# A change to a kernel

A Trainium2 kernel in Tile. Each change is traced through the code before it is run; then its result is given, and at the end why.

## The inputs

From the reference program:

~~~python
D_MODEL = 1024
BATCH = 1
SEQ = 1024
DEPTH = 1
ATT_HEADS = 8
ATT_KV_HEADS = 2
ATT_HEAD_DIM = 64
ATT_GROUP = ATT_HEADS // ATT_KV_HEADS
ATT_Q_DIM = ATT_HEADS * ATT_HEAD_DIM
ATT_KV_DIM = ATT_KV_HEADS * ATT_HEAD_DIM
WINDOW = 128
ATT_BLOCK = 128
ROPE_DIM = ATT_HEAD_DIM // 4
ROPE_THETA = 500000.0
GLA_HEADS = 4
GLA_KEY_DIM = D_MODEL // 2
GLA_VAL_DIM = D_MODEL
GLA_DK = GLA_KEY_DIM // GLA_HEADS
GLA_DV = GLA_VAL_DIM // GLA_HEADS
GLA_GATE_RANK = 16
GLA_GATE_NORM = 16.0
GLA_CHUNK = 64
N_EXPERTS = 16
EXPERT_FF = D_MODEL
CAPACITY_FACTOR = 2
PLE_DIM = 256
EPS = 1e-6
IN_SIZES = (ATT_Q_DIM, ATT_KV_DIM, ATT_KV_DIM,
            GLA_KEY_DIM, GLA_KEY_DIM, GLA_VAL_DIM, GLA_VAL_DIM,
            GLA_GATE_RANK, GLA_GATE_RANK, D_MODEL, D_MODEL)
IN_DIM = ATT_Q_DIM + 2 * ATT_KV_DIM + 2 * GLA_KEY_DIM + 2 * GLA_VAL_DIM + 2 * GLA_GATE_RANK + 2 * D_MODEL
kernel_name = "hybrid_swa_gla_ecmoe_block"
_drawn_inputs = setup_inputs
def setup_inputs(seed: int = 0) -> dict:
    key = jax.random.key(seed)
    ks = jax.random.split(key, 32)
    f32 = jnp.float32
    L, D = DEPTH, D_MODEL
    def w(k, shape, fan_in):
        return jax.random.normal(k, shape, f32) * (fan_in ** -0.5)
    def gain(k, shape):
        return 1.0 + 0.1 * jax.random.normal(k, shape, f32)
    x = jax.random.normal(ks[0], (BATCH, SEQ, D), f32)
    p = jax.random.normal(ks[1], (L, BATCH, SEQ, PLE_DIM), f32)
    offsets = jax.random.randint(ks[2], (BATCH, 1), 0, 1024, dtype=jnp.int32)
    positions = jnp.arange(SEQ, dtype=jnp.int32)[None, :] + offsets
    return {
        "x": x,
        "p": p,
        "positions": positions,
        "norm_mix": gain(ks[3], (L, D)),
        "w_in": w(ks[4], (L, D, IN_DIM), D),
        "gla_gate_up_fwd": w(ks[5], (L, GLA_GATE_RANK, GLA_KEY_DIM), GLA_GATE_RANK),
        "gla_gate_bias_fwd": 1.0 + 0.5 * jax.random.normal(ks[6], (L, GLA_KEY_DIM), f32),
        "gla_gate_up_bwd": w(ks[7], (L, GLA_GATE_RANK, GLA_KEY_DIM), GLA_GATE_RANK),
        "gla_gate_bias_bwd": 1.0 + 0.5 * jax.random.normal(ks[8], (L, GLA_KEY_DIM), f32),
        "attn_sink": 0.5 * jax.random.normal(ks[9], (L, ATT_HEADS), f32),
        "gla_norm": gain(ks[10], (L, GLA_VAL_DIM)),
        "w_branch_attn": w(ks[11], (L, ATT_Q_DIM, D), ATT_Q_DIM),
        "w_branch_gla": w(ks[12], (L, GLA_VAL_DIM, D), GLA_VAL_DIM),
        "w_out": w(ks[13], (L, D, D), D),
        "norm_ffn": gain(ks[14], (L, D)),
        "w_router": w(ks[15], (L, D, N_EXPERTS), D),
        "w_exp_gate": w(ks[16], (L, N_EXPERTS, D, EXPERT_FF), D),
        "w_exp_up": w(ks[17], (L, N_EXPERTS, D, EXPERT_FF), D),
        "w_exp_down": w(ks[18], (L, N_EXPERTS, EXPERT_FF, D), EXPERT_FF),
        "norm_ple": gain(ks[19], (L, D)),
        "w_ple_gate": w(ks[20], (L, D, D), D),
        "w_ple": w(ks[21], (L, PLE_DIM, D), PLE_DIM),
        "norm_final": gain(ks[22], (D,)),
    }
def setup_inputs(seed=0):
    import zlib
    import numpy as np
    out = dict(_drawn_inputs(seed))
    spreads = {}
    factors = {'attn_sink': 8.0, 'norm_ple': 3.221}
    for name, (base, spread) in spreads.items():
        noise = np.random.default_rng([zlib.crc32(name.encode()), seed]).standard_normal(out[name].shape)
        drawn = base * np.exp(spread * noise) if base else spread * noise
        out[name] = __import__('jax').numpy.asarray(drawn.astype(out[name].dtype))
    for name, factor in factors.items():
        out[name] = (out[name] * factor).astype(out[name].dtype)
    return out
~~~

## The kernel

This version passes the check below. Parts that the changes do not touch are left out, as marked.

~~~python
import math
from contextlib import ExitStack, contextmanager
from functools import partial
import concourse.bass as bass
import concourse.tile as tile
from concourse import mybir
from concourse._compat import with_exitstack
F32 = mybir.dt.float32
F32R = mybir.dt.float32r
BF16 = mybir.dt.bfloat16
I32 = mybir.dt.int32
U8 = mybir.dt.uint8
# ... lines 13 to 16 left out
X = mybir.AxisListType.X
T = 1024
NT = 8
D = 1024
KC = 8
# ... lines 22 to 26 left out
SIZE = {F32: 4, F32R: 4, I32: 4, BF16: 2, U8: 1}
class Lines:
    def __init__(self, pool, behind=0):
        self.pool, self.behind = pool, behind
    def tile(self, shape, dt, behind=0, **kw):
        n = math.prod(shape[1:])
        if self.behind:
            at = behind // SIZE[dt]
            t = self.pool.tile([shape[0], n + self.behind // SIZE[dt]], dt, **kw)[:, at:at + n]
            return self.shaped(t, shape)
        per = 128 // SIZE[dt]
        if n % per == 0:
            return self.pool.tile(shape, dt, **kw)
        return self.shaped(self.pool.tile([shape[0], -(-n // per) * per], dt, **kw)[:, 0:n], shape)
# ... lines 41 to 46 left out
def lines(pool, behind=0):
    with pool as p:
        yield Lines(p, behind)
# ... lines 50 to 56 left out
):
# ... lines 58 to 64 left out
    def pool(name, bufs=1, side=None, space=None, behind=0):
        kw = {}
        if side:
            kw["side"] = side
        if space is not None:
            kw["space"] = space
        if space != DRAM:
            kw["reuse_waits"] = "tile"
        made = tc.tile_pool(name=name, bufs=bufs, **kw)
        return made if space is not None or name == "small" else lines(made, behind)
    ctx.enter_context(tc.tile_pool(name="edge", bufs=1, side="right")).tile([128, 24], F32, name="edge")
    const = ctx.enter_context(pool("const"))
    small = ctx.enter_context(pool("small", bufs=3))
    ctx.enter_context(tc.tile_pool(name="edge_small", bufs=1)).tile([128, EDGE_SMALL], F32, name="edge_small")
# ... lines 79 to 81 left out
    BUFS = {"mm": 2, "tr": 2, "a": 2, "b": 2}
    def bank(tag="mm"):
        return ps.tile([128, 512], F32, tag=tag, name="ps_" + tag, bufs=BUFS[tag])
    def bcast_row(ap1d, n):
        return bass.AP(tensor=ap1d.tensor, offset=ap1d.offset, ap=[[0, 128], [1, n]])
    in_order, behind = [False], [None]
    def on_pe(ins):
        if in_order[0]:
            if behind[0] is not None:
                tc.add_manual_dep(ins.ins, behind[0].name,
                                  mybir.DependencyInfo(mybir.DependencyClass.NoSync, mybir.DependencyReason.DATA),
                                  reason="program order")
            behind[0] = ins.ins
        return ins
    def matmul(*args, **kw):
        return on_pe(nc.tensor.matmul(*args, **kw))
    def turn(*args):
        return on_pe(nc.tensor.transpose(*args))
    def split(hi, lo, src, eng=nc.vector):
        return nc.scalar.copy(hi, src), eng.tensor_sub(lo, src, hi)
# ... lines 102 to 105 left out
    def rstd_of(ssum, n, n_col=1, sp=None, eng=nc.vector):
        sp = sp or small
        shape = [128, n_col]
        v = sp.tile(shape, F32, name=f"rs_v{n_col}")
        eng.tensor_scalar(v, ssum, 1.0 / n, EPS, op0=ALU.mult, op1=ALU.add)
# ... lines 111 to 113 left out
        eng.tensor_scalar(y.bitcast(I32), t.bitcast(I32), -1.0, float(0x5F3759DF), op0=ALU.mult, op1=ALU.add)
        for c in (-3.0, -12.0, None):
# ... lines 116 to 120 left out
            if c is not None:
                eng.scalar_tensor_tensor(y, t, c, y, op0=ALU.add, op1=ALU.mult)
            else:
                eng.tensor_scalar(t, t, -0.5 / 4096, 1.5 / 16, op0=ALU.mult, op1=ALU.add)
                eng.tensor_mul(y, y, t)
        return y
    ident = const.tile([128, 128], F32, name="ident")
    nc.gpsimd.memset(ident, 1.0)
    nc.gpsimd.affine_select(ident, ident, pattern=[[1, 128]], compare_op=ALU.is_equal,
# ... lines 130 to 135 left out
    aT_h = aT_pool.tile([128, KC, T], F32R, name="aT_h")
    aT_l = aT_pool.tile([128, KC, T], F32R, name="aT_l")
    sinkb = const.tile([128, 8], F32, name="sinkb")
    cols = const.tile([128, 40], F32, name="cols")
    gnorm, nfcol, plcol, posc = cols[:, 0:8], cols[:, 16:24], cols[:, 24:32], cols[:, 32:40]
# ... lines 141 to 143 left out
    def small_constants(tmpc, after, behind):
# ... lines 145 to 149 left out
        nc.scalar.dma_start(sinkb, bcast_row(sink, 8))
# ... lines 151 to 153 left out
        pt = bank("a")
        turn(pt[:, 0:32], gst, ident[0:32, 0:32])
        turn(pt[:, 32:40], posf, ident[0:8, 0:8])
        nc.vector.tensor_copy(cols, pt[:, 0:40])
# ... lines 158 to 160 left out
        with tc.issue_after(behind):
            nc.vector.tensor_copy(identb, ident)
            nc.vector.tensor_scalar(bmask, jp, 0.0, None, op0=ALU.is_lt)
            nc.vector.tensor_scalar(tri, jp, 0.0, None, op0=ALU.is_ge)
            nc.vector.tensor_scalar(nsink, sinkb, -1.0, None, op0=ALU.mult)
    cosT = const.tile([128, 8, 8], F32, name="cosT")
    sinT = const.tile([128, 8, 8], F32, name="sinT")
    iot = const.tile([128, 128], BF16, name="iot")
    nc.gpsimd.iota(iot, pattern=[[1, 128]], base=1, channel_multiplier=0, allow_small_or_imprecise_dtypes=True)
    tok = const.tile([128, NT, 2], BF16, name="tok")
    nc.gpsimd.iota(tok[:, :, 0], pattern=[[128, NT]], base=0, channel_multiplier=0, allow_small_or_imprecise_dtypes=True)
    nc.gpsimd.iota(tok[:, :, 1], pattern=[[0, NT]], base=0, channel_multiplier=1, allow_small_or_imprecise_dtypes=True)
    posT = const.tile([128, NT, NE], BF16, name="posT")
    TOK = 192
    whl = ctx.enter_context(pool("whl", bufs=4, behind=256))
    def piece(loads, kc=KC, n=256, hl=None, cuts=1, eng=nc.vector, behind=0):
        raw = wraw.tile([128, kc, n], F32, tag="raw", name="raw")
        h, l = [(hl or whl).tile([128, kc, n], F32R, tag=x if hl else "hi", name=x, behind=behind)
                for x in ("wh", "wl")]
        for i in range(cuts):
            ks = slice(i * kc // cuts, (i + 1) * kc // cuts)
            for c0, ap in loads:
                nc.sync.dma_start(raw[:, ks, c0:c0 + ap.shape[1]], ap.rearrange("(c p) n -> p c n", p=128)[:, ks])
        for i in range(cuts):
            ks = slice(i * kc // cuts, (i + 1) * kc // cuts)
            split(h[:, ks], l[:, ks], raw[:, ks], eng[i] if type(eng) is tuple else eng)
        return h, l
    def proj_tok(ps_ap, w, t, c0, n):
        tt = slice(t * 128, (t + 1) * 128)
# ... lines 190 to 201 stand in the diff
    sg_d = dram.tile([2, D, T], F32, name="sg_d")
    m1_d = dram.tile([D, T], F32, name="m1_d")
    oT_d = dram.tile([D, T], F32, name="oT_d")
    b_d = dram.tile([4, 4, 128, 512], F32, name="b_d")
# ... lines 206 to 219 stand in the diff
                    nc.gpsimd.dma_start(sg_d[g, r0:r0 + 128, half * 512:half * 512 + 512], s1)
            if type(sg) is not list:
                nc.gpsimd.dma_start(sg_d[g, r0:r0 + 128].rearrange("p (h t) -> p h t", h=2), sg)
    sB = ExitStack()
    qtp = sB.enter_context(pool("qtp", bufs=NT))
    atA = sB.enter_context(pool("atA", bufs=2))
    gp = sB.enter_context(pool("gp"))
    new_sg = lambda: gp.tile([128, 2, 512], F32, tag="sgr", name="sgr", bufs=2)
    kT_h = atA.tile([128, 2, T], F32R, name="kT_h", bufs=1)
    kT_l = atA.tile([128, T], F32R, name="kT_l", bufs=1)
    va = atA.tile([128, NT, 128], F32, name="va", bufs=1)
    identb = atA.tile([128, 128], BF16, name="identb", bufs=1)
    amask = atA.tile([128, 2, 128], BF16, name="amask", bufs=1)
    nc.gpsimd.memset(amask, 0.0)
    nc.gpsimd.affine_select(amask[:, 0], amask[:, 0], pattern=[[1, 128]], compare_op=ALU.is_ge,
                            fill=-1e30, base=0, channel_multiplier=-1)
    nc.gpsimd.affine_select(amask[:, 1], amask[:, 1], pattern=[[-1, 128]], compare_op=ALU.is_ge,
                            fill=-1e30, base=0, channel_multiplier=1)
    nsink = atA.tile([128, 8], F32, name="nsink", bufs=1)
    def rope(dst, t, nh, pre):
        v = dst.rearrange("p (h d) -> p h d", d=64)
        t1, t2 = v[:, :, 0:8], v[:, :, 8:16]
        cs = cosT[:, t].unsqueeze(1).to_broadcast([128, nh, 8])
        sn = sinT[:, t].unsqueeze(1).to_broadcast([128, nh, 8])
        tm = [atA.tile([128, nh, 8], F32, name=f"{pre}{i}", bufs=1) for i in range(4)]
        nc.vector.tensor_tensor(tm[0], t1, cs, op=ALU.mult)
        nc.vector.tensor_tensor(tm[1], t2, sn, op=ALU.mult)
        nc.vector.tensor_tensor(tm[2], t2, cs, op=ALU.mult)
# ... lines 248 to 250 left out
    def kv_tile(t):
        pq = bank("mm")
        proj_tok(pq[:, 0:256], w_kv, t, 0, 256)
        nc.vector.tensor_copy(va[:, t], pq[:, 128:256])
        kt = atA.tile([128, 128], F32, name="kt", bufs=1)
        nc.scalar.copy(kt, pq[:, 0:128])
        rope(kt, t, 2, "rk")
        return kt
    def k_turned(t, kt):
        pt = bank("a")
        tt = slice(t * 128, (t + 1) * 128)
        turn(pt[:, 0:128], kt, ident)
        for g in range(2):
            r, o = [slice(i * 64, i * 64 + 64) for i in (g, 1 - g)]
            nc.scalar.copy(kT_h[r, g, tt], pt[r, 0:128])
            nc.gpsimd.tensor_copy(kT_h[o, g, tt], kT_h[r, g, tt])
            nc.vector.tensor_sub(kT_l[r, tt], pt[r, 0:128], kT_h[r, g, tt])
    qts, qT, w_q = [], {}, []
    def q_proj(t):
        qt = qtp.tile([128, 512], F32, name="qt")
        pq = bank("b")
        for g in range(2):
            proj_tok(pq[:, g * 256:(g + 1) * 256], w_q[g], t, 0, 256)
        nc.scalar.copy(qt.rearrange("p (c g d) -> p g c d", g=2, d=64),
                       pq.rearrange("p (g c d) -> p g c d", g=2, d=64))
        rope(qt, t, 8, "rq")
        qts.append(qt)
    with pool("wqp", behind=256) as wqp, pool("pro", bufs=2) as pro, pool("pro1") as pro1:
# ... lines 279 to 281 left out
        def load_x(t):
            xt = pro.tile([128, D], F32, name="xt", bufs=4)
            nc.sync.dma_start(xt, x[t * 128:(t + 1) * 128])
            xts.append(xt)
        load_x(0)
        nc.sync.dma_start(nmix, bcast_row(norm_mix, D))
        w_kv = piece([(0, w_in[:, C_KA:C_KA + 256])], cuts=2, eng=(nc.vector, nc.gpsimd), behind=TOK)
        load_x(1)
        w_q.append(piece([(0, w_in[:, 0:256])], cuts=2, behind=TOK))
        load_x(2)
        w_q.append(piece([(0, w_in[:, 256:512])], hl=wqp, cuts=2, behind=64))
        load_x(3)
        rs = {}
        def norm_tile(t):
            if t + 4 < NT:
                load_x(t + 4)
            if t in (0, 1, 2, 4, 6):
                grp = range(t, t + (2 if t > 1 else 1))
                for u in grp:
                    junk = pro.tile([128, D], F32, name="a")
                    nc.scalar.activation(junk, xts[u], AF.Square, accum_out=ss[:, u:u + 1])
# ... lines 303 to 308 left out
            else:
                for cs, eng in ((slice(0, 512), nc.vector), (slice(512, D), nc.gpsimd)):
                    eng.tensor_mul(a[:, cs], xts[t][:, cs], nmix[:, cs])
                diag = pro1.tile([128, 128], F32, name="diag")
                made = nc.vector.tensor_scalar(diag, ident, rs[t], None, op0=ALU.mult)
            for g in range(2):
                pt = bank("tr")
                for c in range(4):
                    o, i = slice(c * 128, (c + 1) * 128), slice((g * 4 + c) * 128, (g * 4 + c + 1) * 128)
                    if t:
                        turn(pt[:, o], a[:, i], ident)
# ... lines 320 to 322 left out
                turned = split(aT_h[sl], aT_l[sl], pt.rearrange("p (c t) -> p c t", c=4))[1]
# ... lines 324 to 327 left out
        def rotary():
# ... lines 329 to 336 left out
            nc.vector.tensor_scalar(nrd, ang, 1.0 / (2 * math.pi), MAGIC, op0=ALU.mult, op1=ALU.add)
            nc.vector.tensor_scalar(nrd, nrd, -MAGIC, None, op0=ALU.add)
            for c in (C1, C2, C3):
                nc.vector.scalar_tensor_tensor(ang, nrd, -c, ang, op0=ALU.mult, op1=ALU.add)
            nc.vector.tensor_scalar(ang, ang, 3.1415925, -3.1415925, op0=ALU.min, op1=ALU.max)
            nc.scalar.activation(sinT, ang, AF.Sin)
            nc.scalar.activation(cosT, ang, AF.Sin, scale=0.5)
            nc.vector.tensor_mul(cosT, cosT, cosT)
            nc.vector.tensor_scalar(cosT, cosT, -2.0, 1.0, op0=ALU.mult, op1=ALU.add)
# ... lines 346 to 360 left out
    def z_proj():
        with pool("zw") as zw:
            wz = zw.tile([128, KC, 32], F32, name="wz")
            nc.scalar.dma_start(wz, w_in[:, C_Z:C_Z + 32].rearrange("(c p) n -> p c n", p=128))
            wzp = zw.tile([128, KC, 64], F32R, name="wzp")
            split(wzp[:, :, 0:32], wzp[:, :, 32:64], wz)
            nc.gpsimd.memset(zT[96:128].bitcast(F32), 1.0)
            for half in range(2):
                hs = slice(half * 512, half * 512 + 512)
                pz = bank()
                for k in range(KC):
                    if k:
                        matmul(pz[0:32], wzp[:, k, 0:32], aT_l[:, k, hs], start=False, stop=False)
                    matmul(pz[0:64], wzp[:, k], aT_h[:, k, hs], start=k == 0, stop=k == KC - 1)
                    if k == 0:
                        matmul(pz[0:32], wzp[:, k, 0:32], aT_l[:, k, hs], start=False, stop=False)
                z2 = zw.tile([32, 512], F32, name="z2", bufs=2)
                nc.scalar.copy(z2, pz[32:64])
                z = zw.tile([32, 512], F32, name="z", bufs=2)
                nc.vector.tensor_add(z, z2, pz[0:32])
                nc.scalar.copy(zT[0:32, hs], z)
                nc.gpsimd.tensor_copy(zT[32:64, hs], zT[0:32, hs])
                nc.vector.tensor_sub(zT[64:96, hs], z, zT[0:32, hs])
            U0 = zw.tile([128, 2, 512], F32, name="U0")
            nc.gpsimd.memset(U0, 0.0)
            for d, (up, bias) in enumerate(((up_f, bias_f), (up_b, bias_b))):
                for b in range(3):
                    nc.scalar.dma_start(U0[b * 32 + d * 16:b * 32 + d * 16 + 16, d], up)
                for b in range(2):
                    nc.scalar.dma_start(U0[96 + b:97 + b, d], bias.unsqueeze(0))
            nc.scalar.copy(U, U0)
# ... lines 392 to 398 left out
            nc.vector.tensor_scalar(him, lowm, -1.0, 1.0, op0=ALU.mult, op1=ALU.add)
            nc.vector.tensor_copy(U[32:64], ul[32:64])
            nc.vector.tensor_scalar(ul[96:128], ul[96:128], lowm[96:128], None, op0=ALU.mult)
            nc.vector.scalar_tensor_tensor(U[96:128], U[96:128].bitcast(F32), him[96:128], ul[96:128],
                                           op0=ALU.mult, op1=ALU.add)
    gate_proj(0, 0, new_sg)
    z_proj()
    with pool("lp") as lp:
        one = lp.tile([128, 128], F32, name="one")
        nc.gpsimd.memset(one, 1.0)
        for h in range(4):
            if h:
                gate_proj(0, h, new_sg)
            lt = lp.tile([128, 4, 512], F32, name="lt", bufs=2)
            lm = lp.tile([128, 4, 512], F32, name="lm", bufs=2)
            for u in (3, 2, 1, 0):
                pp = bank("a")
# ... lines 416 to 420 left out
            nc.scalar.activation(lt, lt, AF.Exp, scale=-1.0)
            nc.scalar.activation(lt, lt, AF.Ln, bias=1.0)
            mid = small.tile([128, 4, 2, 2], F32, name="mid")
            for u in (3, 2, 1, 0):
                nc.vector.tensor_sub(lt[:, u], lm[:, u], lt[:, u])
                for c in range(4):
                    ls = slice(c * 128, c * 128 + 128)
                    a, b = lm[:, u, ls], lt[:, u, ls]
                    if c >= 2:
                        a, b = a[:, ::-1], b[:, ::-1]
                    nc.vector.tensor_tensor_scan(a, one, b, 0.0, op0=ALU.mult, op1=ALU.add)
                bc = lm[:, u].rearrange("p (c l) -> p c l", l=128)
                md = mid[:, u].rearrange("p d c -> p (d c)")
                nc.vector.tensor_copy(md, bc[:, :, 63])
                nc.gpsimd.tensor_tensor(bc, bc, md.unsqueeze(2).to_broadcast([128, 4, 128]), op=ALU.subtract)
                nc.gpsimd.dma_start(b_d[h, u], lm[:, u])
            nc.scalar.activation(em[:, h].rearrange("p d (u c) -> p d u c", c=2),
                                 mid.rearrange("p u d c -> p d u c"), AF.Exp, scale=1.0 / 16)
    sU.close()
    ap2 = sB.enter_context(pool("at2", bufs=2))
    def q_tile(t):
        pt = bank("tr")
        for c in range(4):
            turn(pt[:, c * 128:(c + 1) * 128], qts[t][:, c * 128:(c + 1) * 128], ident)
        qhl = ap2.tile([128, 2, 4, 128], F32R, name="qT")
        pt = pt.rearrange("p (c t) -> p c t", c=4)
        for g in range(2):
            r, o = [slice(i * 64, i * 64 + 64) for i in (g, 1 - g)]
            nc.scalar.copy(qhl[r, g], pt[r])
# ... lines 450 to 490 stand in the diff
            rd = small.tile([128, 2, 2], F32, name="rd")
            nc.vector.tensor_add(rd, den, es)
            nc.vector.reciprocal(rd, rd)
            for g in range(2):
# ... lines 495 to 553 stand in the diff
    g2 = sC.enter_context(pool("g2"))
    gnh = g2.tile([128, 8], F32, name="gnh")
    nc.vector.tensor_scalar(gnh, gnorm, 0.5, None, op0=ALU.mult)
    def gla_head(h):
        hc = slice(h * 128, (h + 1) * 128)
        w_v = piece([(0, w_in[:, C_VG + h * 256:C_VG + (h + 1) * 256])], behind=TOK)
        v_h = g2.tile([128, NT, 256], F32R, name="v_h")
        v_l = g1.tile([128, NT, 256], F32R, name="v_l")
        for u in range(4):
            pv = bank().rearrange("p (a n) -> p a n", a=2)
            for a in range(2):
                proj_tok(pv[:, a], w_v, 2 * (3 - u) + a, 0, 256)
            tt = slice(2 * (3 - u), 2 * (3 - u) + 2)
            split(v_h[:, tt], v_l[:, tt], pv)
        w_qk = piece([(0, w_in[:, C_QG + h * 128:C_QG + (h + 1) * 128]),
                      (128, w_in[:, C_KG + h * 128:C_KG + (h + 1) * 128])])
        egm = g2.tile([128, 2, 8], F32, name="egm", bufs=2)
        Q = {}
        def half_qk(half):
            qr = g1.tile([128, 512], F32, name="qr")
            kr = g1.tile([128, 512], F32, name="kr")
            pq = bank()
            proj_T(pq, w_qk, half, 0)
            nc.scalar.mul(qr, pq, 128.0 ** -0.5)
            pk = bank()
            proj_T(pk, w_qk, half, 128)
            nc.scalar.copy(kr, pk)
            return qr, kr
        def quarter(u, qr, kr):
# ... lines 583 to 588 left out
            nc.scalar.activation(ep, bd, AF.Exp, scale=1.0 / 16)
            nc.scalar.activation(en, bd, AF.Exp, scale=-1.0 / 16)
            cs = slice(2 * u, 2 * u + 2)
            epc = ep.rearrange("p d (c l) -> p d c l", l=128)
            nc.vector.tensor_copy(egm[:, 0, cs], epc[:, 0, :, 127])
            nc.vector.tensor_copy(egm[:, 1, cs], epc[:, 1, :, 0])
# ... lines 595 to 598 left out
            split(qf[0], qf[1], ep[:, 0])
            split(qb[0], qb[1], ep[:, 1])
            pt = bank("tr")
            for i in range(4):
                turn(pt[:, i * 128:(i + 1) * 128],
                                    en.rearrange("p d l -> p (d l)")[:, i * 128:(i + 1) * 128], ident)
# ... lines 605 to 607 left out
            split(ktk[0], ktk[1], pt4)
# ... lines 609 to 611 left out
        def state(prev, f, kv):
# ... lines 613 to 615 left out
            else:
                nc.vector.scalar_tensor_tensor(w, prev[0], prev[1], kv, op0=ALU.mult, op1=ALU.add)
# ... lines 618 to 631 left out
        def intra(u):
            ensure(u)
            _, _, ep, en, _ = Q[u]
            pa = bank("a").rearrange("p (d c l) -> p d c l", d=2, c=2)
# ... lines 636 to 640 left out
            nc.scalar.copy(am, pa[:, 0])
# ... lines 642 to 645 left out
            split(amh, aml, am)
            AM[u] = amh, aml
        intra(3)
        for u in (3, 2, 1, 0):
            qf, qb, _, _, ktk = Q[u]
            amh, aml = AM[u]
            po = bank("b").rearrange("p (a n) -> p a n", a=2)
            for j in (1, 0):
# ... lines 654 to 656 left out
                pk = bank("a").rearrange("p (d n) -> p d n", d=2)
                if n > 0:
                    mm3(pk[:, 1], ktk[0][:, 1, j], ktk[1][:, 1, j], v_h[:, n], v_l[:, n], True, True)
                    ensure((n - 1) // 2)
                    f = small.tile([128, 1], F32, name="fb")
                    nc.vector.tensor_mul(f, egm[:, 1, n:n + 1], em[:, h, 1, n - 1:n])
                    st, sp = state(st, f, pk[:, 1])
                if n < 7:
                    mm3(pk[:, 0], ktk[0][:, 0, j], ktk[1][:, 0, j], v_h[:, n], v_l[:, n], True, True)
                    nc.scalar.copy(kvf[:, n], pk[:, 0])
                if j == 0 and u:
                    intra(u - 1)
                mm3(po[:, j], amh[:, j], aml[:, j], v_h[:, n], v_l[:, n], True, old is None)
                if old is not None:
                    mm3(po[:, j], qb[0][:, ls], qb[1][:, ls], old[0], old[1], False, True)
            nc.scalar.copy(oa[:, 2 * u:2 * u + 2], po)
        w_r = piece([(0, w_in[:, C_RG + h * 256:C_RG + (h + 1) * 256])])
        w_g = gate_piece(1, 3) if h == 3 else None
        st, sp = None, None
        for n in range(1, 8):
            f = small.tile([128, 1], F32, name="ff")
            nc.vector.tensor_mul(f, egm[:, 0, n - 1:n], em[:, h, 0, n:n + 1])
            st, sp = state(st, f, kvf[:, n - 1])
            po = bank("b")
            qf = Q[n // 2][0]
            ls = slice((n % 2) * 128, (n % 2) * 128 + 128)
            mm3(po[:, 0:256], qf[0][:, ls], qf[1][:, ls], sp[0], sp[1], True, True)
            nc.vector.tensor_add(oa[:, n], po[:, 0:256], oa[:, n])
        rT = g2.tile([128, 2, T], F32, name="rT")
        for c in range(2):
            for half in range(2):
                pr = bank()
                proj_T(pr, w_r, half, c * 128)
                th = g2.tile([128, 512], F32, name="th")
                nc.scalar.activation(th, pr, AF.Tanh, scale=0.5)
                nc.vector.scalar_tensor_tensor(rT[:, c, half * 512:half * 512 + 512], th, 1.0, pr,
                                               op0=ALU.add, op1=ALU.mult)
        dst = rT if h < 3 else wraw.tile([128, 2, T], F32, tag="raw", name="raw")
        ss = small.tile([128, NT], F32, name="ss8")
        for n in range(NT):
            jk = g2.tile([128, 256], F32, tag="am", name="jk")
            nc.scalar.activation(jk, oa[:, n], AF.Square, accum_out=ss[:, n:n + 1])
# ... lines 699 to 701 left out
        for c in range(2):
            for half in range(2):
                pt = bank("tr")
                for i in range(4):
                    turn(pt[:, i * 128:(i + 1) * 128],
                                        oa[:, half * 4 + i, c * 128:(c + 1) * 128], ident)
                hs = slice(half * 512, half * 512 + 512)
                nc.vector.scalar_tensor_tensor(dst[:, c, hs], pt, gnh[:, 2 * h + c:2 * h + c + 1], rT[:, c, hs],
# ... lines 710 to 723 left out
    def parts(raw, shape, pools, eng=nc.vector):
        hi, lo = [slot(p, shape, F32R) for p in pools]
        nc.scalar.copy(hi, raw)
# ... lines 727 to 737 left out
    def mpiece(w, k0, c0, rawp, pools, eng=nc.vector, gain=None, queue=nc.sync):
        raw = loaded(rawp, (4, 512), w[k0 * 128:(k0 + 4) * 128, c0:c0 + 512], queue)
# ... lines 740 to 748 left out
    def bg_load(q, p):
        return loaded(p, (KC, 256), w_bg[:, q * 256:(q + 1) * 256])
    bg = [parts(bg_load(0, rawX), (KC, 256), LL)]
    oT = []
    for h, rp in enumerate((rawX, wraw, rawX)):
        oT.append(parts(loaded(rp, (2, T), oT_d[h * 256:(h + 1) * 256]), (2, T), AA if h < 2 else (rawB, rawB)))
    after_oT = last_load[0]
    oT.append(parts(oT_last, (2, T), (rawE, rawE)))
    with pool("sgp", bufs=2, side="right") as sgp:
        gate_proj(1, 3, lambda: [sgp.tile([128, 512], F32, name="sgh") for _ in range(2)], w_g)
# ... lines 759 to 762 left out
    mT = [slot(rawC, (KC, 256)) for _ in range(4)]
    for q in range(4):
        if q + 1 < 4:
            bg.append(parts(bg_load(q + 1, wraw if q == 0 else rawX), (KC, 256), LL))
        wh, wl = bg[q]
        rows = slice(q * 256, q * 256 + 256)
        sg2, m12, pms = [], [], {}
        for half in range(2):
            hs = slice(half * 512, half * 512 + 512)
            sg = mg.tile([128, 2, 512], F32, name="sg2")
            m1 = mg.tile([128, 2, 512], F32, name="m1r")
            with tc.issue_after(after_oT):
                nc.sync.dma_start(sg, sg_d[1, rows, hs].rearrange("(c p) t -> p c t", p=128))
                nc.sync.dma_start(m1, m1_d[rows, hs].rearrange("(c p) t -> p c t", p=128))
            sg2.append(sg)
            m12.append(m1)
        groups = [(half, c) for half in range(2) for c in range(2)]
        if q == 0:
            order = [(k, g) for k in range(KC) for g in groups]
        else:
            order = [(k, (half, c)) for half in range(2) for k in range(KC) for c in range(2)]
        for k, (half, c) in order:
            if k == 0:
                pms[half, c] = bank("b" if half else "mm")
            hs = slice(half * 512, half * 512 + 512)
            cs = slice(c * 128, c * 128 + 128)
            mm3(pms[half, c], wh[:, k, cs], wl[:, k, cs], oT[k // 2][0][:, k % 2, hs], oT[k // 2][1][:, k % 2, hs],
                k == 0, k == KC - 1)
            if k == KC - 1:
                sg = sg2[half][:, c]
                nc.vector.scalar_tensor_tensor(sg, sg, 1.0, pms[half, c], op0=ALU.add, op1=ALU.mult)
                for i in range(2):
                    ts = slice(i * 256, i * 256 + 256)
                    nc.vector.tensor_add(mT[2 * half + i][:, 2 * q + c], sg[:, ts], m12[half][:, c, ts])
# ... lines 797 to 810 left out
    wr = o1.tile([128, KC, 32], F32, name="wr")
# ... lines 812 to 814 left out
    for k in range(KC):
# ... lines 816 to 820 left out
    top, b1, b2, part, other = [o1.tile([128, 128], F32, name=x) for x in ("top", "b1", "b2", "part", "other")]
    for z in (*[cand[t] for t in (0, 4, 6, 7)], other):
        nc.gpsimd.memset(z, 0.0)
    def largest(src, dst, n):
        for r in range(n // 8):
            m8 = dst[:, 8 * r:8 * r + 8]
            nc.vector.max(m8, src)
            if r < n // 8 - 1:
                nc.vector.match_replace(out=src, in_to_replace=m8, in_values=src, imm_value=-1.0)
# ... lines 830 to 847 left out
    def beside(src, n, pairs):
        for a, b in pairs:
            nc.vector.tensor_copy(other[a * 32:a * 32 + 16, 0:n], src[b * 32:b * 32 + 16, 0:n])
    def sorted_tiles(t):
# ... lines 852 to 859 left out
        return joined(b1[0:80, 0:2 * n], part[0:80, 0:n], other[0:80, 0:n], b2[0:80, 0:2 * n])
# ... lines 861 to 863 left out
    def four_tiles():
        s = sorted_tiles(0)
        beside(s, 128, ((0, 1), (2, 3)))
        s = merged(s[0:80], other[0:80], slice(0, 80), b2)
        beside(s, 128, ((0, 2),))
        merged(s[0:NE], other[0:NE], slice(0, NE), top)
    def two_tiles():
        s = sorted_tiles(4)
        beside(s, 128, ((0, 2),))
        s = merged(s[0:NE], other[0:NE], slice(0, NE), b2)
        merged(top[0:NE], s, slice(0, NE), top)
    def one_tile(t):
        s = sorted_tiles(t)
        beside(s, 64, ((0, 2),))
        return joined(cand[0][0:NE], s[0:NE, 0:64], other[0:NE, 0:64], top2[0:NE])
    top2 = o1.tile([128, 128], F32, name="top2")
    def msplit(t):
        hl = slot(rawB, (2, KC, 128), F32R)
        split(hl[:, 0], hl[:, 1], mT[t // 2][:, :, t % 2 * 128:t % 2 * 128 + 128])
# ... lines 883 to 886 left out
    def p_turned(raw, pT):
        for g in range(2):
            pt = bank("tr")
            for c in range(4):
                turn(pt[:, c * 128:(c + 1) * 128],
                                    raw[:, 2 * g + c // 2, c % 2 * 128:c % 2 * 128 + 128], ident)
            sl = slice(2 * g, 2 * g + 2)
            split(pT[:, 0, sl], pT[:, 1, sl], pt.rearrange("p (t c k) -> p t c k", t=2, c=2))
    def p_product(pw, pT, wp, i, halves=range(2)):
        for c in halves:
            cc = slice(c * 512, c * 512 + 512)
            po = bank("b")
            for k in range(2):
                mm3(po, pT[:, 0, i, k], pT[:, 1, i, k], wp[0][:, k, cc], wp[1][:, k, cc], k == 0, k == 1)
            nc.scalar.mul(pw[:, i % 2, cc], po, 0.5)
    hts, rss, logits, hl = {}, {}, {}, {0: msplit(0)}
    def w_half(t, c, between):
# ... lines 904 to 911 left out
        po = bank("mm")
        for k in range(KC):
            if k in between:
                between[k]()
            w = wo[k // 4, c]
            mm3(po, mh[:, k], ml[:, k], w[0][:, k % 4], w[1][:, k % 4], k == 0, k == KC - 1)
        cc = slice(c * 512, c * 512 + 512)
        nc.vector.scalar_tensor_tensor(ht[:, cc], po, 0.5, ht[:, cc], op0=ALU.mult, op1=ALU.add)
        if c == 1:
            nc.gpsimd.dma_start(h_d[tt], ht)
            ss = small.tile([128, 1], F32, name="ss")
            junk = o2.tile([128, D], BF16, name="junk", bufs=1)
            nc.scalar.activation(junk, ht, AF.Square, accum_out=ss)
            rss[t] = rstd_of(ss, D)
    hTs = {}
    def h_turned(t):
        hT = hTs[t] = o2.tile([128, KC, 128], F32, name="hT", bufs=1)
        for g in range(2):
            pt = bank("tr")
            for c in range(4):
                turn(pt[:, c * 128:(c + 1) * 128],
                                    hts[t][:, (g * 4 + c) * 128:(g * 4 + c + 1) * 128], ident)
            nc.scalar.copy(hT[:, g * 4:g * 4 + 4], pt.rearrange("p (c t) -> p c t", c=4))
    def router(t):
        hT = hTs[t]
        pl = bank("a")
        for k in range(KC):
# ... lines 939 to 941 left out
        nc.scalar.copy(lg4, pl[:, 0:128])
    def affinities(t):
        rs = rss[t]
        pa = bank("a")
        turn(pa[:, 0:128], logits[t], ident)
        lg = small.tile([128, NE], F32, name="lg")
        nc.vector.tensor_reduce(lg, pa[:, 0:128].rearrange("p (g e) -> p e g", g=4)[:, 0:NE], axis=X, op=ALU.add)
        nmx = small.tile([128, 1], F32, name="nmx1")
        nc.vector.tensor_reduce(nmx, lg, axis=X, op=ALU.max, negate=True)
        nc.vector.tensor_mul(nmx, nmx, rs)
        aff = affA[:, t]
        den = small.tile([128, 1], F32, name="den1")
        nc.scalar.activation(aff, lg, AF.Exp, bias=nmx, scale=rs, accum_out=den)
        rd = small.tile([128, 1], F32, name="rd1")
        nc.vector.reciprocal(rd, den)
        nc.vector.tensor_scalar(aff, aff, rd, None, op0=ALU.mult)
    def aff_turned(t):
        nonlocal placed
        aff, rs = affA[:, t], rss[t]
        pa = bank("a")
        turn(pa[0:NE, 0:128], aff, ident)
        n = 128 // cut[t]
        for q in range(cut[t]):
# ... lines 965 to 967 left out
            else:
                placed = nc.scalar.copy(to, by).ins
# ... lines 970 to 981 left out
    in_order[0] = True
    for t in range(NT):
        was = [{}, {}]
        if t:
            was = [{3: partial(h_turned, t - 1), 6: partial(router, t - 1)},
                   {1: partial(affinities, t - 1), (3 if t > 5 else 7): partial(aff_turned, t - 1)}]
# ... lines 988 to 992 left out
        if t == 5:
            pT = slot(rawC, (2, 4, 2, 128), F32R)
            p_turned(p_raw, pT)
    def p_half(n):
# ... lines 997 to 1000 left out
        p_product(pw, pT, wp, i, (c,))
# ... lines 1002 to 1015 left out
    nc.vector.tensor_reduce(cg[:, 0:1], gtl[:, 0], axis=X, op=ALU.min)
    nc.vector.tensor_scalar(gtl[:, 1], gtl[:, 0], cg[:, 0:1], None, op0=ALU.is_gt)
    nc.vector.tensor_reduce(cg[:, 1:2], gtl[:, 1], axis=X, op=ALU.add)
    pt = bank("a")
    for i in range(2):
        turn(pt[:, i * NE:(i + 1) * NE], cg[:, i:i + 1].to_broadcast([NE, 128]), ident[0:NE, 0:NE])
# ... lines 1022 to 1027 left out
    pr = bank("a")
# ... lines 1029 to 1039 left out
    nc.vector.tensor_tensor(sl1, pr[:, 1], thr[:, 1:2].to_broadcast([128, NT, NE]), op=ALU.add)
    nc.vector.tensor_tensor(sl1, sl1, msk[:, 1], op=ALU.mult)
    nc.vector.tensor_tensor(posT, sl0, sl1, op=ALU.add)
    st = {}
    idxs = eg.tile([128, NE], I32, name="idxs", bufs=1)
    def tokens(e):
# ... lines 1046 to 1048 left out
        pi = bank("a")
# ... lines 1050 to 1052 left out
        ins = nc.vector.tensor_scalar(idx, pi[:, 0:1], pi[:, 1:2], None, op0=ALU.add).ins
        st[e] = dict(idx=idx)
        return ins
    def gather(e):
        xg = st[e]["xg"] = eg.tile([128, TW], F32, name="xg", bufs=1)
        return nc.gpsimd.indirect_dma_start(
            out=xg, out_offset=None, in_=xn_d[:, :],
            in_offset=bass.IndirectOffsetOnAxis(ap=st[e]["idx"][:, 0:1], axis=0)).ins
# ... lines 1061 to 1071 left out
    def turned(src, th, tl, g, tag):
        pt = bank(tag)
        for c in range(4):
            turn(pt[:, c * 128:(c + 1) * 128],
                                      src[:, (g * 4 + c) * 128:(g * 4 + c + 1) * 128], ident)
        return split(th[:, g * 4:g * 4 + 4], tl[:, g * 4:g * 4 + 4], pt.rearrange("p (c t) -> p c t", c=4))
    def quarter_of(po, src, w, q):
# ... lines 1079 to 1081 left out
        hi, lo = [slot(rawE if n % 3 == 2 else whl, (2, D), F32R) for _ in range(2)]
        with ExitStack() as es:
# ... lines 1084 to 1086 left out
            lo_ins[0] = split(hi, lo, raw)[1].ins
# ... lines 1088 to 1095 left out
    def hl_pair(po, name, **kw):
        return [po.tile([128, KC, 128], F32R, name=name + x, **kw) for x in ("_h", "_l")]
# ... lines 1098 to 1101 left out
    def begin(e):
        st[e]["xt"] = hl_pair(e2, "xt")
        col = st[e]["col"] = eg.tile([128, NE + 1], F32, name="col", bufs=NE)
        for g in range(2):
            here, _ = turned(st[e]["xg"], *st[e]["xt"], g, "a")
        with tc.issue_after(here.ins):
            nc.scalar.copy(col, st[e]["xg"][:, D:TW])
    def gate(e, after):
        s = st[e]
        s["hid"] = e2.tile([128, D], F32, name="hid")
        pg = two_banks()
# ... lines 1113 to 1146 left out
    def tokens_of(e, after=None):
# ... lines 1148 to 1150 left out
    def ahead(e):
        if e < NE:
            begin(e)
        if e + 1 < NE:
            gather(e + 1)
# ... lines 1156 to 1167 left out
    in_order[0] = False
# ... lines 1169 to 1174 left out
    pT = next_slot((2, 4, 2, 128), F32R)
# ... lines 1176 to 1185 left out
    def rows(src, t, n=2):
# ... lines 1187 to 1204 left out
        pt = bank("tr")
# ... lines 1206 to 1216 left out
        nc.scalar.activation(junk, ht, AF.Square, accum_out=ss)
# ... lines 1218 to 1221 left out
    def ple(t):
# ... lines 1223 to 1228 left out
        for i, (c0, n) in enumerate(groups):
            po = bank("mm")
            for k in range(KC):
                w = wg[k // 4, c0 // 512]
                ws = slice(c0 % 512, c0 % 512 + n)
                mm3(po[:, 0:n], nT[0][:, k], nT[1][:, k], w[0][:, k % 4, ws], w[1][:, k % 4, ws], k == 0, k == KC - 1)
            cc = slice(c0, c0 + n)
            sg = f2.tile([128, 512], F32, name="sg3")[:, 0:n]
# ... lines 1237 to 1240 left out
        sm = small.tile([128, 1], F32, name="ssm")
# ... lines 1242 to 1258 left out
def kernel(**inputs):
# ... lines 1260 to 1265 left out
    arrays, args = {}, []
    for name in _INS:
        a = _np.ascontiguousarray(inputs[name])
        arrays[f"in_{name}_dram"] = a
        args.append(nc.dram_tensor(f"in_{name}_dram", a.shape, _mybir.dt.from_np(a.dtype), kind="ExternalInput").ap())
    for i, (shape, dtype) in enumerate(_OUTS):
        dt = _mybir.dt.from_np(_np.dtype(dtype))
        args.append(nc.dram_tensor(f"out_{i}_dram", shape, dt, kind="ExternalOutput").ap())
# ... lines 1274 to 1278 left out
~~~

## The check

Each version is built for the chip and then run in the instruction-level simulator with its race detector on. The run must end, and the outputs must be finite and agree with the reference within bounds. A version can fail by a data race, a semaphore race, a deadlock, NaN or inf, wrong values, a read of memory that it has not written, or a refusal by the build. The simulator fills memory that was never written with NaN and refuses most reads of bytes that still belong to an earlier tile. Tile gives a tile its slot at its first write; tiles of one tag take their slots in the order in which the code first writes them, while other ready work may be reordered; a deadlock over slots is found when the kernel is built.

## Change 1, to the kernel above

~~~diff
--- before.py
+++ after.py
@@ -190,12 +190,16 @@
         for k in range(KC):
             mm3(ps_ap, aT_h[:, k, tt], aT_l[:, k, tt], w[0][:, k, c0:c0 + n], w[1][:, k, c0:c0 + n],
                 k == 0, k == KC - 1)
-    def proj_T(ps_ap, w, half, c0, src=None, nk=KC):
+    def proj_T(*args, **kw):
+        for _ in steps_T(*args, **kw):
+            pass
+    def steps_T(ps_ap, w, half, c0, src=None, nk=KC):
         sh, sl = src or (aT_h, aT_l)
         tt = slice(half * 512, half * 512 + 512)
         for k in range(nk):
             mm3(ps_ap, w[0][:, k, c0:c0 + 128], w[1][:, k, c0:c0 + 128], sh[:, k, tt], sl[:, k, tt],
                 k == 0, k == nk - 1)
+            yield
     sZ = ExitStack()
     zp = sZ.enter_context(pool("zp"))
     em = zp.tile([128, 4, 2, 8], F32, name="em")
@@ -206,14 +210,19 @@
     def gate_piece(g, q):
         base = (C_GA, C_GG)[g]
         return piece([(0, w_in[:, base + q * 256: base + (q + 1) * 256])])
-    def gate_proj(g, q, new, w=None, cols=range(2)):
+    def gate_proj(*args, **kw):
+        for _ in gate_steps(*args, **kw):
+            pass
+    def gate_steps(g, q, new, w=None, ahead=None):
         w = w or gate_piece(g, q)
-        for c in cols:
+        for c in range(2):
+            if c and ahead:
+                ahead()
             r0 = (q * 2 + c) * 128
             sg = new()
             for half in range(2):
                 pg = bank("mm")
-                proj_T(pg, w, half, c * 128)
+                yield from steps_T(pg, w, half, c * 128)
                 s1 = sg[half] if type(sg) is list else sg[:, half]
                 nc.scalar.activation(s1, pg, AF.Tanh, scale=0.5)
                 if type(sg) is list:
@@ -450,41 +459,41 @@
             nc.vector.tensor_sub(qhl[o, g], pt[r], qhl[r, g])
         qT[t] = qhl
     atT = {}
-    def attn_block(b):
+    S = {}
+    def around(b):
         lo_b, hi_b = max(0, b - 1), min(NT - 1, b + 1)
-        nk = hi_b - lo_b + 1
-        if b % 4 == 0:
-            atT[b // 4] = (ap2.tile([128, 4, 512], F32R, name="atT_h", bufs=1),
-                           ap2.tile([128, 4, 512], F32R, name="atT_l", bufs=1))
-        ah, al = atT[b // 4]
-        qhl = qT[b]
-        ks = slice(lo_b * 128, (hi_b + 1) * 128)
+        return lo_b, hi_b - lo_b + 1
+    sinks = [v.rearrange("p (g c) -> p g c", g=2) for v in (sinkb, nsink)]
+    def scores(i, c):
+        b, cp = i // 2, i % 2
+        lo_b, nk = around(b)
+        qhl, hc = qT[b], 2 * cp + c
+        ks = slice(lo_b * 128, (lo_b + nk) * 128)
         n = nk * 128
-        sinks = [v.rearrange("p (g c) -> p g c", g=2) for v in (sinkb, nsink)]
-        for cp in range(2):
+        if c == 0:
+            S[i] = ([[None] * 2 for _ in range(2)], small.tile([128, 2, 2], F32, name="nmx"),
+                    small.tile([128, 2, 2], F32, name="den"))
+        sm, nmx, den = S[i]
+        pss = [bank("a") for _ in range(2)]
+        for g in range(2):
+            matmul(pss[g][:, 0:n], qhl[:, g, hc], kT_h[:, g, ks], start=True, stop=False)
+        for g in range(2):
+            r = slice(g * 64, g * 64 + 64)
+            matmul(pss[g][:, 0:n], qhl[r, g, hc], kT_l[r, ks], start=False, stop=False)
+        for g in range(2):
+            if b > 0:
+                matmul(pss[g][:, 0:128], identb, amask[:, 0], start=False, stop=b == NT - 1)
+            if b < NT - 1:
+                matmul(pss[g][:, n - 128:n], identb, amask[:, 1], start=False, stop=True)
+        for g in range(2):
+            sm[g][c] = ap2.tile([128, 384], F32, name="sm", bufs=8)
+            nm = nmx[:, g, c:c + 1]
+            nc.vector.tensor_reduce(nm, pss[g][:, 0:n], axis=X, op=ALU.max, negate=True)
+            nc.vector.tensor_scalar(nm, nm, 0.125, sinks[1][:, g, hc:hc + 1], op0=ALU.mult, op1=ALU.min)
+            nc.scalar.activation(sm[g][c][:, 0:n], pss[g][:, 0:n], AF.Exp, bias=nm, scale=0.125,
+                                 accum_out=den[:, g, c:c + 1])
+        if c == 1:
             cs = slice(2 * cp, 2 * cp + 2)
-            sm = [[ap2.tile([128, 384], F32, name="sm", bufs=6) for _ in range(2)] for _ in range(2)]
-            nmx = small.tile([128, 2, 2], F32, name="nmx")
-            den = small.tile([128, 2, 2], F32, name="den")
-            for c in range(2):
-                hc = 2 * cp + c
-                pss = [bank("a") for _ in range(2)]
-                for g in range(2):
-                    matmul(pss[g][:, 0:n], qhl[:, g, hc], kT_h[:, g, ks], start=True, stop=False)
-                for g in range(2):
-                    r = slice(g * 64, g * 64 + 64)
-                    matmul(pss[g][:, 0:n], qhl[r, g, hc], kT_l[r, ks], start=False, stop=False)
-                for g in range(2):
-                    if b > 0:
-                        matmul(pss[g][:, 0:128], identb, amask[:, 0], start=False, stop=b == NT - 1)
-                    if b < NT - 1:
-                        matmul(pss[g][:, n - 128:n], identb, amask[:, 1], start=False, stop=True)
-                for g in range(2):
-                    nm = nmx[:, g, c:c + 1]
-                    nc.vector.tensor_reduce(nm, pss[g][:, 0:n], axis=X, op=ALU.max, negate=True)
-                    nc.vector.tensor_scalar(nm, nm, 0.125, sinks[1][:, g, hc:hc + 1], op0=ALU.mult, op1=ALU.min)
-                    nc.scalar.activation(sm[g][c][:, 0:n], pss[g][:, 0:n], AF.Exp, bias=nm, scale=0.125,
-                                         accum_out=den[:, g, c:c + 1])
             es = small.tile([128, 2, 2], F32, name="es")
             nc.vector.tensor_add(es, sinks[0][:, :, cs], nmx)
             nc.scalar.activation(es, es, AF.Exp)
@@ -495,59 +504,129 @@
                 for c in range(2):
                     nc.vector.tensor_scalar(sm[g][c][:, 0:n], sm[g][c][:, 0:n], rd[:, g, c:c + 1],
                                             None, op0=ALU.mult)
-            po = bank("b")[:, 0:256]
-            for j in range(nk):
-                pt = bank("tr")
-                for g in range(2):
-                    for c in range(2):
-                        o = (g * 2 + c) * 128
-                        turn(pt[:, o:o + 128], sm[g][c][:, j * 128:(j + 1) * 128], ident)
-                pT = ap2.tile([128, 512], F32, name="PT", bufs=3)
-                nc.scalar.copy(pT, pt)
-                for g in range(2):
-                    r = slice(g * 64, g * 64 + 64)
-                    matmul(po[r], va[:, lo_b + j, r], pT[:, g * 256:g * 256 + 256],
-                                     start=j == 0, stop=j == nk - 1)
-            qs = slice((b % 4) * 128, (b % 4) * 128 + 128)
-            split(ah[:, cs, qs], al[:, cs, qs], po.rearrange("p (c t) -> p c t", c=2))
-    n_m1 = [0]
-    def m1_half(half, q):
+    def weighted(i, between):
+        b, cp = i // 2, i % 2
+        lo_b, nk = around(b)
+        sm = S.pop(i)[0]
+        po = bank("b")[:, 0:256]
+        pTs = {}
+        def sm_turned(j):
+            pt = bank("tr")
+            for g in range(2):
+                for c in range(2):
+                    o = (g * 2 + c) * 128
+                    turn(pt[:, o:o + 128], sm[g][c][:, j * 128:(j + 1) * 128], ident)
+            pTs[j] = ap2.tile([128, 512], F32, name="PT", bufs=3)
+            nc.scalar.copy(pTs[j], pt)
+        sm_turned(0)
+        sm_turned(1)
+        for j in range(nk):
+            between(j)
+            for g in range(2):
+                r = slice(g * 64, g * 64 + 64)
+                matmul(po[r], va[:, lo_b + j, r], pTs[j][:, g * 256:g * 256 + 256], start=j == 0, stop=j == nk - 1)
+            if j + 2 < nk:
+                sm_turned(j + 2)
+        cs = slice(2 * cp, 2 * cp + 2)
+        if b // 4 in atT:
+            at_split(b, cs, po.rearrange("p (c t) -> p c t", c=2))
+        else:
+            if cp == 0:
+                whole[b] = qtp.tile([128, 512], F32, name="qt")
+            kept[b, cp] = whole[b][:, cp * 256:cp * 256 + 256]
+            nc.scalar.copy(kept[b, cp], po)
+    kept, whole = {}, {}
+    def at_split(b, cs, src):
+        ah, al = atT[b // 4]
+        qs = slice((b % 4) * 128, (b % 4) * 128 + 128)
+        split(ah[:, cs, qs], al[:, cs, qs], src)
+    def at_half(half):
+        atT[half] = (ap2.tile([128, 4, 512], F32R, name="atT_h", bufs=1),
+                     ap2.tile([128, 4, 512], F32R, name="atT_l", bufs=1))
+        for (b, cp), v in kept.items():
+            at_split(b, slice(2 * cp, 2 * cp + 2), v.rearrange("p (c t) -> p c t", c=2))
+    def m1_piece(q):
         wba_v = w_ba.rearrange("(g c d) n -> g d c n", g=2, d=64)
-        hs = slice(half * 512, half * 512 + 512)
         raw = wraw.tile([128, 4, 512], F32, tag="raw", name="raw")
         for g in range(2):
             nc.sync.dma_start(raw[g * 64:(g + 1) * 64], wba_v[g][:, :, q * 512:(q + 1) * 512])
         wh, wl = [whl.tile([128, 4, 512], F32R, tag="hi", name=x) for x in ("wh", "wl")]
         split(wh, wl, raw)
-        for c2 in range(2):
-            n_m1[0] += 1
-            if n_m1[0] % 3:
+        return wh, wl
+    m1_sg, m1_at = [], [0]
+    def m1_gate():
+        n = m1_at[0]
+        if n < 8:
+            half, r0 = n // 4, n % 4 * 256
+            hs = slice(half * 512, half * 512 + 512)
+            if n % 3:
                 sg = gp.tile([128, 2, 512], F32, tag="sgr", name="sgr", bufs=2)
             else:
                 sg = ap2.tile([128, 2, 512], F32, name="sgm", bufs=1)
+            nc.sync.dma_start(sg, sg_d[0, r0:r0 + 256, hs].rearrange("(c p) t -> p c t", p=128))
+            m1_sg.append(sg)
+            m1_at[0] += 1
+    def m1_steps(half, q, w, ahead=None):
+        hs = slice(half * 512, half * 512 + 512)
+        for c2 in range(2):
+            if c2 and ahead:
+                ahead()
+            if m1_at[0] != 4:
+                m1_gate()
+            sg = m1_sg.pop(0)
             rows = slice(q * 512 + c2 * 256, q * 512 + c2 * 256 + 256)
-            nc.sync.dma_start(sg, sg_d[0, rows, hs].rearrange("(c p) t -> p c t", p=128))
             for c in range(2):
                 pm = bank("mm")
-                proj_T(pm, (wh, wl), 0, (c2 * 2 + c) * 128, src=atT[half], nk=4)
+                yield from steps_T(pm, w, 0, (c2 * 2 + c) * 128, src=atT[half], nk=4)
                 nc.vector.scalar_tensor_tensor(sg[:, c], sg[:, c], 1.0, pm, op0=ALU.add, op1=ALU.mult)
             nc.gpsimd.dma_start(m1_d[rows, hs].rearrange("(c p) t -> p c t", p=128), sg)
-    def half_gate(b):
-        if b % 2:
-            half_w[0] = gate_piece(1, b // 2)
-        gate_proj(1, b // 2 if b % 2 else b // 2 - 1, new_sg, half_w[0], (1 - b % 2,))
-    half_w = [None]
+    jobs = [("g", 0), ("g", 1), ("m", 0, 0), ("m", 0, 1), ("g", 2), ("m", 1, 0), ("m", 1, 1)]
+    ws = {}
+    def prepare(n):
+        if n < len(jobs):
+            kind, *at = jobs[n]
+            ws[n] = gate_piece(1, at[0]) if kind == "g" else m1_piece(at[1])
+            if n in (2, 5):
+                m1_gate()
+    def all_steps():
+        for n, (kind, *at) in enumerate(jobs):
+            ahead = partial(prepare, n + 1)
+            yield from gate_steps(1, at[0], new_sg, ws[n], ahead) if kind == "g" else m1_steps(*at, ws[n], ahead)
+    others = all_steps()
+    n_other, first_m1, second = [0], 64, 96
+    def other(n, upto=160):
+        for _ in range(n):
+            if n_other[0] < (upto if 0 in done else first_m1):
+                next(others, None)
+                n_other[0] += 1
+                if n_other[0] == second:
+                    at_half(1)
+    done = set()
+    prepare(0)
+    at_half(0)
+    in_order[0] = True
     q_tile(0)
-    for b in range(NT):
-        if b + 1 < NT:
-            q_tile(b + 1)
-        attn_block(b)
-        if 0 < b < 7:
-            half_gate(b)
-        if b > 5:
-            m1_half(0, b - 6)
-    m1_half(1, 0)
-    m1_half(1, 1)
+    other(1)
+    scores(0, 0)
+    other(3)
+    scores(0, 1)
+    other(2)
+    units = 2 * NT
+    for i in range(units):
+        if i + 1 < units:
+            scores(i + 1, 0)
+            other(4)
+            scores(i + 1, 1)
+        def between(j):
+            other(1, 125)
+            if j == 1 and i % 2 == 0 and i + 2 < units:
+                q_tile(i // 2 + 1)
+        weighted(i, between)
+        if i == NT - 1:
+            done.add(0)
+        other(1, 125)
+    other(160)
+    in_order[0], behind[0] = False, None
     sB.close()
     sC = ExitStack()
     g1 = sC.enter_context(pool("g1"))
~~~

### Trace

1. Hunks in order.
 - Hunk 1: `proj_T` becomes a driver over generator `steps_T`, which yields after each `mm3`. Operands and start/stop flags are the same.
 - Hunk 2: `gate_proj` becomes a driver over `gate_steps`. It loses `cols`, gains `ahead`, and uses PSUM tag "mm" and an sg tile from `new()`.
 - Hunk 3: `attn_block` splits into `scores(i, c)` (two "a" banks, `sm` with bufs 8 instead of 6, `nmx`, `den`) and the rd/es tail under `c == 1`.
 - Hunk 4: `weighted` (one "b" bank, "tr" banks, PT bufs 3), `kept`/`whole` in tag "qt", `at_half`, `m1_piece`, `m1_gate`, `m1_steps`, the job list, the counter in `other`, the constants 64, 96, 125 and 160, and in-order PE around the loop.

2. Drivers. `for _ in steps_T(...): pass` exhausts the generator, so code after its last yield runs. Earlier calls such as `gate_proj(0, 0, new_sg)` and the later `gate_proj(1, 3, lambda..., w_g)` match the signature `(g, q, new, w)`. No printed caller passes `cols` any more. These hold.

3. `scores`. For i=0: b=0, lo_b=0, nk=2, n=256. The mask matmul on the last 128 columns has stop=True, and b>0 is skipped. For i=7: b=3, lo_b=2, n=384, both masks. For i=15: b=7, lo_b=6, n=256, and only `amask[:, 0]` runs, with stop `b == NT - 1` true. One group is open per bank, so `first_mm` of one group does not clear another's bits. `den` and `nmx` get both c slices before the c==1 tail reads them.

4. Slots of `sm`. Does scores(i+1) run out? sm(i) holds 4 tiles and scores(i+1) adds 4, which makes 8. sm(i-1) was last read in weighted(i-1), already written in the code. bufs=8 covers it. The growth is 3072 bytes; the full total cannot be formed because several pools are left out.

5. `q_tile` and `qT` with bufs=2. At i=0, j=1, q_tile(1) comes before scores(2), which is emitted at i=1. At i=12, q_tile(7) comes before scores(14) at i=13. At i=14, `i + 2 < units` is false. Every qT[b] is written before its reader, and two slots suffice.

6. PSUM tags. "a": two per `scores` call, both consumed before the next call. "tr": `sm_turned(0)`, `(1)`, then q_tile's and `sm_turned(2)`, each evacuated by copies that follow it. "b": one per `weighted`. "mm": only the generator takes it, so a suspended accumulation there is not disturbed by another tag's bank. With in-order PE, every wait points backwards in the code.

7. Step counts. A gate job yields 2 × 2 × 8 = 32. An m1 job yields 2 × 2 × 4 = 16. Cumulative ends: g0 32, g1 64, m(0,0) 80, m(0,1) 96, g2 128, m(1,0) 144, m(1,1) 160.

8. Does an m(0,·) step read `atT[0]` early? The prologue makes 1+3+2 = 6. Unit 0 adds 4+2+1 to 13, unit 1 to 20, units 2 to 6 add 8 each to 60, and unit 7 reaches 64 and stops at `first_m1`. `done.add(0)` follows weighted(7), which wrote block 3, cp 1. Step 65 is the first m step. The order is sound.

9. Second half. Unit 7 ends at 65, unit 8 at 73, unit 9 at 81, unit 10 at 89. In unit 11 the four steps make 93 and the three `between` calls make 96, so `at_half(1)` runs inside `between(2)`. The 96th yield follows the last matmul reading `atT[0]`, so the bufs=1 tile can be released. `kept` then holds (4,0), (4,1), (5,0). Unit 11's own result is tested after that, so `b // 4 in atT` sends (5,1) directly to `at_split`. Nothing is lost.

10. `whole[4]` and `whole[5]` use tag "qt" with 8 slots. By then qts[0] to qts[5] have been read by q_tile, so slots are free. Each cp half is written before its split reads it.

11. Does an m(1,·) step come before block 7? Unit 11 ends at 97, 12 at 105, 13 at 113, 14 at 4+2+1 more = 120, and 15 at 2+1 more = 123. Step 129 belongs to the closing `other(160)`, after weighted(15). This also holds.

12. `m1_gate` order. n=0 is loaded in prepare(2). n=1 and 2 are loaded in job 2, n=3 in job 3. `m1_at[0] != 4` skips a load at job 3 c2=1, which pops n=3. n=4 is loaded in prepare(5), n=5 and 6 in job 5, n=7 in job 6. Rows n%4*256 match q*512+c2*256 each time. Tag "sgr" near n=5: the g2 c=1 tile is released after its store, n=4 is consumed without needing n=5, and no cycle arises. `whl` with 4 slots holds the current and the next piece; the piece before them has had all its matmuls emitted.

13. The end of the generator. Does `other(160)` exhaust `others`? The guard is `if n_other[0] < (upto if 0 in done else first_m1)` with upto=160. From 123 it calls `next` 37 times, to n_other 160, and the remaining loop trips do nothing. The n-th `next` stops at the n-th yield. The 160th yield stands in `steps_T` directly after the final mm3 of m(1,1), c2=1, c=1.

14. What follows that yield? In `m1_steps` it is `nc.vector.scalar_tensor_tensor(sg[:, c], ..., pm, ...)` for c=1, and then `nc.gpsimd.dma_start(m1_d[rows, hs]..., sg)`. Only a 161st `next` would emit them. Earlier jobs' tails are emitted by the first `next` of the following job; the last job has none. The next printed lines are `in_order[0], behind[0] = False, None` and `sB.close()`, with no drain of `others`.

15. Which bytes? half=1, q=1, c2=1: rows 768:1024 and columns 512:1024 of `m1_d`. The only printed writer of `m1_d` is that store. The merge later does `nc.sync.dma_start(m1, m1_d[rows, hs]...)` for q=3, half=1, exactly this region, and then `tensor_add(mT[...], sg, m12[half]...)`. The DRAM there was never written and is NaN-filled, so the read is of unwritten memory.

16. Check of the count. Could a yield be missing, so that 160 calls reach the end? `range(nk)` with nk=KC=8 for gates and nk=4 for m1 gives 3×32+4×16 = 160 exactly, and the constants 64 and 96 agree. The finding stands.

17. Weighing. The pipeline order, slots and banks close. The missing tail is certain on every schedule. Its first expected sign is the q=3, half=1 load of a `m1_d` block that nobody wrote. The forecast is a read of never-written memory, with a NaN report as the other form of the same fault.

Verdict before the run: it reads memory that it has not written, or goes out of bounds (chance of passing: 4 in 100).

### Result

The version produced NaN or inf.

~~~text
NonfiniteError: m1_d_109 has 131072 nan elements, 100%
~~~

## Trying a fix

Steps 13 to 15 found this fault. The 131072 NaN elements in `m1_d_109` equal 256 × 512, the size of step 15's unwritten block, and 100% fits an access lying wholly inside it. The repair must resume `others` past its 160th yield.

~~~diff
--- before.py
+++ after.py
@@ -626,5 +626,6 @@
             done.add(0)
         other(1, 125)
-    other(160)
+    for _ in others:
+        pass
     in_order[0], behind[0] = False, None
     sB.close()
~~~

Draining `others` runs the remaining 37 steps and then the last `scalar_tensor_tensor` and store, still before `sB.close()`. `at_half(1)` already ran at step 96, so bypassing the counter loses nothing. The added tail takes no new tile and issues no matmul; the pools keep their size. A race or wrong value later in the kernel, hidden so far by the NaN, is the remaining risk, and a small one. Chance of passing: 91 in 100.

The patched version passed the check.

The run confirms that draining `others` closes the fault and that no further one shows in the simulator; the patched version was not run on a chip. It cures the fault: the missing product and store now run, with the change's interleaving unaltered and no order added. It gives up nothing, since the closing call stood after the loop anyway. The other drivers printed, `proj_T` and `gate_proj`, already exhaust their generators.

## Why change 1 failed

The deciding rule is Python's: a generator's lines after its last yield run only on one more `next`. Before the change, `m1_half(1, 1)` was a plain function call, which always reached its store. A chip would be harmed too, since the merge would add whatever that DRAM held. The NaN fill itself belongs to the simulator.

The trace in hindsight. The forecast had the right cause; the checker reported NaN in `m1_d`, where the trace ranked a refused read first and named NaN as the other form of the fault. Steps 13 to 16 decided it, and they hold.

Step 6 is false in its order, "then q_tile's and `sm_turned(2)`": at j = 0 `sm_turned(j + 2)` is emitted when nk = 3, and `q_tile` follows in `between(1)`; with nk = 2 there is no `sm_turned(2)`. The finding does not depend on it.

Step 4 left the space total open, with several pools not printed. The patched version keeps bufs=8 and passes, so the space suffices.

To carry over. When straight code becomes a generator advanced by a counted number of `next` calls, compare the count with the yields and look at what stands after the final yield. If the count does not exceed the yields, that tail is not emitted.
